# A change to a kernel

A Trainium2 kernel in Tile. Each change is traced through the code before it is run; then its result is given, and at the end why.

## The inputs

From the reference program:

~~~python
D_MODEL = 1024
BATCH = 1
SEQ = 1024
DEPTH = 1
MEM_LEN = 256
FOX_HEAD_DIM = 64
FOX_WIDTH = D_MODEL // 2
FOX_HEADS = FOX_WIDTH // FOX_HEAD_DIM
HGRN_KDIM = 128
HGRN_VDIM = 128
HGRN_WIDTH = D_MODEL - FOX_WIDTH
HGRN_HEADS = HGRN_WIDTH // HGRN_VDIM
IN_COLS = 3 * FOX_WIDTH + FOX_HEADS + 4 * HGRN_WIDTH
XATTN_HEADS = 4
XATTN_HEAD_DIM = D_MODEL // XATTN_HEADS
D_FF = 2816
CONV_WIDTH = 3
Q_BLOCK = 128
HGRN_CHUNK = 64
LN_EPS = 1e-5
RMS_EPS = 1e-6
ALPHA = (2.0 * DEPTH) ** 0.25
BETA = (8.0 * DEPTH) ** -0.25
kernel_name = 'hymba_fox_hgrn2_convffn_deepnorm'
_drawn_inputs = setup_inputs
def setup_inputs(seed: int = 0) -> dict:
    key = jax.random.key(seed)
    ks = jax.random.split(key, 24)
    f32 = jnp.float32
    nrm = lambda k, shp, s: jax.random.normal(k, shp, f32) * s
    d_is = D_MODEL ** -0.5
    col_scale = jnp.concatenate([
        jnp.ones((2 * FOX_WIDTH,), f32), jnp.full((FOX_WIDTH,), BETA, f32),
        jnp.ones((FOX_HEADS + 2 * HGRN_WIDTH,), f32), jnp.full((HGRN_WIDTH,), BETA, f32),
        jnp.ones((HGRN_WIDTH,), f32)])
    kv_scale = jnp.concatenate([jnp.ones((D_MODEL,), f32), jnp.full((D_MODEL,), BETA, f32)])
    return {
        'x': nrm(ks[0], (BATCH, SEQ, D_MODEL), 1.0),
        'mem': nrm(ks[1], (BATCH, MEM_LEN, D_MODEL), 1.0),
        'w_in': nrm(ks[2], (DEPTH, D_MODEL, IN_COLS), d_is) * col_scale,
        'b_fox_f': jax.random.uniform(ks[3], (DEPTH, FOX_HEADS), f32, 1.0, 4.0),
        'hgrn_lb_logits': nrm(ks[4], (DEPTH + 1, HGRN_WIDTH), 0.5),
        'hgrn_norm_g': 1.0 + nrm(ks[5], (DEPTH, HGRN_WIDTH), 0.02),
        'w_out': nrm(ks[6], (DEPTH, D_MODEL, D_MODEL), d_is * BETA),
        'ln1_g': 1.0 + nrm(ks[7], (DEPTH, D_MODEL), 0.02),
        'ln1_b': nrm(ks[8], (DEPTH, D_MODEL), 0.02),
        'xa_wq': nrm(ks[9], (DEPTH, D_MODEL, D_MODEL), d_is),
        'xa_wkv': nrm(ks[10], (DEPTH, D_MODEL, 2 * D_MODEL), d_is) * kv_scale,
        'xa_wo': nrm(ks[11], (DEPTH, D_MODEL, D_MODEL), d_is * BETA),
        'ln2_g': 1.0 + nrm(ks[12], (DEPTH, D_MODEL), 0.02),
        'ln2_b': nrm(ks[13], (DEPTH, D_MODEL), 0.02),
        'ffn_w_up': nrm(ks[14], (DEPTH, D_MODEL, 2 * D_FF), d_is),
        'ffn_conv_w': nrm(ks[15], (DEPTH, CONV_WIDTH, 2 * D_FF), CONV_WIDTH ** -0.5),
        'ffn_conv_b': nrm(ks[16], (DEPTH, 2 * D_FF), 0.02),
        'ffn_w_down': nrm(ks[17], (DEPTH, D_FF, D_MODEL), D_FF ** -0.5 * BETA),
        'ln3_g': 1.0 + nrm(ks[18], (DEPTH, D_MODEL), 0.02),
        'ln3_b': nrm(ks[19], (DEPTH, D_MODEL), 0.02),
    }
def setup_inputs(seed=0):
    import zlib
    import numpy as np
    out = dict(_drawn_inputs(seed))
    spreads = {}
    factors = {'hgrn_norm_g': 21.463,
     'ln1_g': 2.74,
     'ln1_b': 2.898,
     'ln2_g': 2.772,
     'ffn_conv_b': 6.77,
     'ln3_g': 8.447,
     'ln3_b': 8.259,
     'ln2_b': 6.306}
    for name, (base, spread) in spreads.items():
        noise = np.random.default_rng([zlib.crc32(name.encode()), seed]).standard_normal(out[name].shape)
        drawn = base * np.exp(spread * noise) if base else spread * noise
        out[name] = __import__('jax').numpy.asarray(drawn.astype(out[name].dtype))
    for name, factor in factors.items():
        out[name] = (out[name] * factor).astype(out[name].dtype)
    return out
~~~

## The kernel

This version passes the check below.

~~~python
import math
from contextlib import ExitStack
from itertools import chain, islice
import concourse.bass as bass
import concourse.tile as tile
from concourse import mybir
from concourse.masks import make_identity
from concourse._compat import with_exitstack
F32 = mybir.dt.float32
F32R = mybir.dt.float32r
U8 = mybir.dt.uint8
AF = mybir.ActivationFunctionType
ALU = mybir.AluOpType
P = 128
S = 1024
D = 1024
ALPHA = 2.0 ** 0.25
LN_EPS = 1e-5
RMS_EPS = 1e-6
FAR = 1e30
D_FF = 2816
NF = D_FF // P
NSLOT = 47
FOX_RING, LAST_RING = 10, 10
HP = 0
WT = [1.6, 2.6, 3.6, 4.6]
WRING = 4
KV1, KV2 = 2, 2
WO0 = -8.0
H0R, HR, FR, KR, XR = 1.8, 1.1, 1.25, 1.6, 1.5
PV = "t"
C_FQ, C_FK, C_FV, C_FF = 0, 512, 1024, 1536
C_HQ, C_HF, C_HI, C_HG = 1544, 2056, 2568, 3080
class Slots:
    def __init__(self, pool, n):
        self.pool = pool
        self.free_list = list(range(n))
        self.where = {}
        self.count = 0
    def get(self, shape, dtype=F32, name="t"):
        i = self.free_list.pop(0)
        self.count += 1
        t = self.pool.tile(shape, dtype, tag=f"slot{i}", name=f"{name}_{self.count}", bufs=1)
        self.where[id(t)] = (i, t)
        return t
    def reserve(self, n):
        sub = Slots(self.pool, 0)
        sub.free_list = [self.free_list.pop(0) for _ in range(n)]
        sub.count = 100000 + self.count * 100
        return sub
    def give_back(self, sub):
        assert not sub.where
        self.free_list += sub.free_list
    def put(self, *tiles):
        for t in tiles:
            i, _ = self.where.pop(id(t))
            self.free_list.append(i)
@with_exitstack
def hybrid_block(ctx: ExitStack, tc: tile.TileContext, x, mem, w_in, b_fox_f, lb_logits, norm_g, w_out,
                 ln1_g, ln1_b, xa_wq, xa_wkv, xa_wo, ln2_g, ln2_b, w_up, conv_w, conv_b, w_down,
                 ln3_g, ln3_b, out):
    nc = tc.nc
    x, mem, w_in, w_out = x[0], mem[0], w_in[0], w_out[0]
    xa_wq, xa_wkv, xa_wo = xa_wq[0], xa_wkv[0], xa_wo[0]
    w_up, conv_w, w_down, out = w_up[0], conv_w[0], w_down[0], out[0]
    const = ctx.enter_context(tc.tile_pool(name="const", bufs=1))
    rawp = ctx.enter_context(tc.tile_pool(name="rawp", bufs=3))
    slotp = ctx.enter_context(tc.tile_pool(name="slotp", bufs=1))
    small = ctx.enter_context(tc.tile_pool(name="small", bufs=4))
    psum = ctx.enter_context(tc.tile_pool(name="psum", bufs=2, space=bass.MemoryType.PSUM))
    dram = ctx.enter_context(tc.tile_pool(name="dram", bufs=1, space=bass.MemoryType.DRAM))
    slots = Slots(slotp, NSLOT)
    get, put = slots.get, slots.put
    wslots = slots.reserve(WRING)
    def bank(tag, shape=(P, 512)):
        if tag == "S" and shape[1] == 512:
            return bank(tag, (P, 1024))[:, :512]
        return psum.tile(list(shape), F32, tag=tag, name=f"ps_{tag}", bufs={"pj": 1, "t": 3, "S": 2}[tag])
    nc.scalar.preload_act_table_set("natural_log_exp_and_others")
    ident = const.tile([P, P], F32, name="ident")
    make_identity(nc, ident)
    tri = const.tile([P, P], F32, name="tri")
    nc.gpsimd.memset(tri, 0.0)
    nc.gpsimd.affine_select(tri, tri, [[-1, P]], ALU.is_ge, FAR, base=0, channel_multiplier=1)
    LEVELS = [64, 32, 16, 8, 4, 2, 1]
    lmask = const.tile([P, 8, 64], U8, name="lmask")
    mtmp = const.tile([P, P], F32, name="mtmp")
    for li, m in enumerate(LEVELS):
        nb = 64 // m
        v = mtmp[:, :64].rearrange("p (b r) -> p b r", r=m)
        nc.gpsimd.memset(mtmp, 1.0)
        nc.gpsimd.affine_select(v, v, [[-2 * m, nb], [0, m]], ALU.is_ge, 0.0, base=0, channel_multiplier=1)
        nc.gpsimd.affine_select(v, v, [[2 * m, nb], [0, m]], ALU.is_ge, 0.0, base=m - 1, channel_multiplier=-1)
        nc.vector.tensor_copy(lmask[:, li, :], mtmp[:, :64])
    imask = const.tile([P, P], U8, name="imask")
    nc.vector.tensor_copy(imask, ident)
    mhalf = const.tile([P, 4], F32, name="mhalf")
    nc.gpsimd.memset(mhalf, -0.5)
    def load_rows_T(dst, parts):
        rows = get([P, P], name="prow")
        n = 0
        for ap in parts:
            nc.gpsimd.dma_start(rows[n:n + ap.shape[0], :], ap)
            n += ap.shape[0]
        ps = bank("t")
        nc.tensor.transpose(ps[:, :n], rows[:n, :], ident[:n, :n])
        nc.vector.tensor_copy(dst, ps[:, :n])
        put(rows)
    x1_dram = dram.tile([S, D], F32, name="x1_dram")
    x2_dram = dram.tile([S, D], F32, name="x2_dram")
    c_dram = dram.tile([8, S], F32, name="c_dram")
    mix_dram = [dram.tile([D, 512], F32, name=f"mix{t}") for t in range(2)]
    att_dram = [dram.tile([D, 512], F32, name=f"att{t}") for t in range(2)]
    def mm(o, l, r, start, stop):
        nc.tensor.matmul(o, l, r, start=start, stop=stop)
    def mm3(o, lh, ll, rh, rl, start, stop):
        mm(o, lh, rh, start, False)
        mm(o, lh, rl, False, False)
        mm(o, ll, rh, False, stop)
    def split(src, h, l, lo="pool"):
        nc.scalar.copy(h, src)
        eng = nc.gpsimd if lo == "pool" else nc.vector
        eng.tensor_tensor(l, src, h.bitcast(F32), ALU.subtract)
    def load_w(ap, col, lo="pool"):
        raw = rawp.tile([P, 8, P], F32, tag="raw", name="raw")
        nc.sync.dma_start(raw, ap[:, col:col + P].rearrange("(k p) c -> p k c", p=P))
        h, l = wslots.get([P, 8, P], F32R, "wh"), wslots.get([P, 8, P], F32R, "wl")
        split(raw, h, l, lo)
        return h, l
    def load_rows(ap, row, lo="pool"):
        raw = rawp.tile([P, D], F32, tag="raw", name="raw")
        nc.sync.dma_start(raw, ap[row:row + P, :])
        h, l = get([P, D], F32R, "wh"), get([P, D], F32R, "wl")
        split(raw, h, l, lo)
        return h, l
    def new_xT():
        return [[[get([P, 2, 512], F32R, "xT") for _ in range(2)] for _ in range(4)] for _ in range(2)]
    def transpose_tile(nat, st, xT):
        half, c = divmod(st, 4)
        for q in range(2):
            ps = bank("t")
            for k in range(4):
                kk = 4 * q + k
                nc.tensor.transpose(ps[:, k * P:(k + 1) * P], nat[:, kk * P:(kk + 1) * P], ident)
            for j in range(2):
                h, l = xT[half][2 * q + j]
                src = ps[:, j * 256:(j + 1) * 256].rearrange("p (k s) -> p k s", k=2)
                cs = slice(c * P, (c + 1) * P)
                nc.scalar.copy(h[:, :, cs], src)
                nc.vector.tensor_tensor(l[:, :, cs], src, h[:, :, cs].bitcast(F32), ALU.subtract)
    def xk(xT, half, k):
        h, l = xT[half][k // 2]
        return h[:, k % 2, :], l[:, k % 2, :]
    def proj_half(w, xT, half, ps):
        wh, wl = w
        for k in range(8):
            rh, rl = xk(xT, half, k)
            mm3(ps, wh[:, k, :], wl[:, k, :], rh, rl, k == 0, k == 7)
    class Stream:
        def __init__(self, todo, ahead=1, lo="pool"):
            self.todo, self.ready, self.ahead, self.lo, self.hp = list(todo), [], ahead, lo, 0
        def load(self):
            if self.todo:
                ap, col = self.todo.pop(0)
                with tc.high_priority(offset=self.hp):
                    self.ready.append((col, load_w(ap, col, self.lo)))
                self.hp = HP
        def take(self, col, ahead=None):
            ahead = self.ahead if ahead is None else ahead
            while self.todo and len(self.ready) < 1 + ahead:
                self.load()
            c, w = self.ready.pop(0)
            assert c == col
            return w
    def proj(stream, col, xT, consume, tags=("pj", "pj")):
        wh, wl = w = stream.take(col)
        for half in range(2):
            ps = bank(tags[half])
            for k in range(8):
                rh, rl = xk(xT, half, k)
                mm3(ps, wh[:, k, :], wl[:, k, :], rh, rl, k == 0, k == 7)
                if k < 7:
                    yield 0.65
            consume(half, ps)
            yield 0.65
        wslots.put(*w)
    def interleave(main, filler, rate, due=0.0):
        for weight in main:
            due += rate * weight
            while due > 0.0:
                due -= next(filler, 1e9)
        for _ in filler:
            pass
    def run(steps):
        for _ in steps:
            pass
    def hs(half):
        return slice(half * 512, (half + 1) * 512)
    win = Stream([(w_in, c + h * P) for h in range(4) for c in (C_HF, C_HQ, C_HG)]
                 + [(w_in, c + p * P) for p in range(4) for c in (C_FV, C_FQ, C_FK)])
    win.load()
    xT = new_xT()
    for st in range(8):
        xt = get([P, D], name="x")
        (nc.sync if st % 2 == 0 else nc.scalar).dma_start(xt, x[st * P:(st + 1) * P, :])
        transpose_tile(xt, st, xT)
        put(xt)
    par = const.tile([P, 12], F32, name="par")
    cw = const.tile([P, 3, 2 * NF], F32, name="cw")
    cb = const.tile([P, 2 * NF], F32, name="cb")
    bff = const.tile([8, 1], F32, name="bff")
    with nc.allow_non_contiguous_dma(reason="eight gate biases"):
        nc.gpsimd.dma_start(bff, b_fox_f.rearrange("o h -> h o"))
    load_rows_T(par, [lb_logits[0].rearrange("(h p) -> h p", p=P), lb_logits[1].rearrange("(h p) -> h p", p=P),
                      norm_g[0].rearrange("(h p) -> h p", p=P)])
    lbr = par[:, 0:8].rearrange("p (r h) -> p r h", r=2)
    gn = par[:, 8:12]
    lb = const.tile([P, 4], F32, name="lb")
    oml = const.tile([P, 4], F32, name="oml")
    lmx = const.tile([P, 4], F32, name="lmx")
    le = const.tile([P, 2, 4], F32, name="le")
    nc.vector.tensor_tensor(lmx, lbr[:, 0], lbr[:, 1], ALU.max)
    nc.vector.tensor_tensor(le[:, 0], lbr[:, 0], lmx, ALU.subtract)
    nc.vector.tensor_tensor(le[:, 1], lbr[:, 1], lmx, ALU.subtract)
    nc.scalar.activation(le, le, AF.Exp)
    nc.vector.tensor_tensor(lmx, le[:, 0], le[:, 1], ALU.add)
    nc.vector.reciprocal(lmx, lmx)
    nc.vector.tensor_tensor(lb, le[:, 0], lmx, ALU.mult)
    nc.vector.tensor_scalar(oml, lb, -1.0, 1.0, ALU.mult, ALU.add)
    nc.vector.tensor_scalar(lb, lb, 1e-19, None, ALU.max)
    def log_sig_parts(z, L):
        nc.scalar.activation(L, z, AF.Abs)
        nc.scalar.activation(L, L, AF.Exp, scale=-1.0)
        nc.scalar.activation(L, L, AF.Ln, bias=1.0)
    hv = []
    def hgrn_proj(h, tags=("pj", "pj")):
        z = get([P, S], name="z")
        yield from proj(win, C_HF + h * P, xT, lambda half, ps: nc.scalar.copy(z[:, hs(half)], ps), tags)
        L = get([P, S], name="L")
        lf = get([P, S], name="lf")
        log_sig_parts(z, L)
        nc.vector.scalar_tensor_tensor(lf, z, 0.0, L, ALU.min, ALU.subtract)
        nc.scalar.activation(lf, lf, AF.Exp)
        nc.scalar.activation(lf, lf, AF.Ln, scale=oml[:, h:h + 1], bias=lb[:, h:h + 1])
        k = z
        nc.vector.scalar_tensor_tensor(k, z, 0.0, L, ALU.max, ALU.add)
        nc.scalar.activation(k, k, AF.Exp, scale=-1.0)
        put(L)
        cum = get([P, 8, P], name="cum")
        nc.vector.tensor_tensor_scan(cum.rearrange("p c s -> p (c s)"), creset.rearrange("p c s -> p (c s)"), lf, 0.0,
                                     ALU.mult, ALU.add)
        put(lf)
        q = get([P, S], name="q")
        yield from proj(win, C_HQ + h * P, xT,
                        lambda half, ps: nc.scalar.activation(q[:, hs(half)], ps, AF.Copy, scale=oml[:, h:h + 1]), tags)
        G = get([P, S], name="G")
        yield from proj(win, C_HG + h * P, xT, lambda half, ps: nc.scalar.copy(G[:, hs(half)], ps), tags)
        L = get([P, S], name="L")
        log_sig_parts(G, L)
        nc.vector.scalar_tensor_tensor(L, G, 0.0, L, ALU.min, ALU.subtract)
        nc.scalar.activation(L, L, AF.Exp)
        nc.vector.scalar_tensor_tensor(G, G, gn[:, h:h + 1], L, ALU.mult, ALU.mult)
        put(L)
        heads[h] = k, cum, q, G
    heads = {}
    def hgrn_main(h):
        k, cum, q, G = heads.pop(h)
        cumf = cum.rearrange("p c s -> p (c s)")
        qe = get([P, 8, P], name="qe")
        nc.scalar.activation(qe, cum, AF.Exp)
        nc.vector.tensor_tensor(qe, qe, q.rearrange("p (c s) -> p c s", c=8), ALU.mult)
        ST = get([P, 8, P], name="ST")
        nc.gpsimd.memset(ST, 0.0)
        for li, m in enumerate(LEVELS):
            nb = S // (2 * m)
            X = get([P, S], name="X")
            Xv = X.rearrange("p (b t m) -> p b t m", t=2, m=m)
            cv = cumf.rearrange("p (b t m) -> p b t m", t=2, m=m)
            kv_ = k.rearrange("p (b t m) -> p b t m", t=2, m=m)
            qv = q.rearrange("p (b t m) -> p b t m", t=2, m=m)
            mid = cv[:, :, 0, m - 1:m].to_broadcast([P, nb, m])
            nc.vector.tensor_tensor(Xv[:, :, 1, :], cv[:, :, 1, :], mid, ALU.subtract)
            if m > 1:
                nc.vector.tensor_tensor(Xv[:, :, 0, :], mid, cv[:, :, 0, :], ALU.subtract)
                nc.scalar.activation(X, X, AF.Exp)
                nc.vector.tensor_tensor(Xv[:, :, 0, :], Xv[:, :, 0, :], kv_[:, :, 0, :], ALU.mult)
            else:
                nc.scalar.activation(Xv[:, :, 1, :], Xv[:, :, 1, :], AF.Exp)
            nc.vector.tensor_tensor(Xv[:, :, 1, :], Xv[:, :, 1, :], qv[:, :, 1, :], ALU.mult)
            lhs = X if m > 1 else k
            ps = bank("t")
            nbc = 64 // m
            for c in range(8):
                mm(ps[:, c * 64:(c + 1) * 64].rearrange("p (b m) -> p b m", m=m), lhs[:, c * P:(c + 1) * P],
                   Xv[:, c * nbc:(c + 1) * nbc, 1, :], True, True)
                yield 3.0 / 8
            dst = ST.rearrange("p c (b t m) -> p c b t m", t=2, m=m)
            nc.vector.copy_predicated(
                dst[:, :, :, 1, :],
                lmask[:, li, :].rearrange("p (b m) -> p b m", m=m).unsqueeze(1).to_broadcast([P, 8, nbc, m]),
                ps.rearrange("p (c b m) -> p c b m", c=8, m=m))
            put(X)
        ps = bank("S", (P, 1024))
        for c in range(8):
            mm(ps[:, c * P:(c + 1) * P], k[:, c * P:(c + 1) * P], q[:, c * P:(c + 1) * P], True, True)
        nc.vector.copy_predicated(ST, imask[:, None, :].to_broadcast([P, 8, P]),
                                  ps.rearrange("p (c t) -> p c t", c=8))
        put(q)
        yield 2.0
        kd = get([P, 8, P], name="kd")
        nc.vector.tensor_tensor(kd, cum[:, :, P - 1:P].to_broadcast([P, 8, P]), cum, ALU.subtract)
        nc.scalar.activation(kd, kd, AF.Exp)
        nc.vector.tensor_tensor(kd, kd, k.rearrange("p (c s) -> p c s", c=8), ALU.mult)
        el = small.tile([P, 8], F32, tag="el", name="el", bufs=2)
        nc.scalar.activation(el, cum[:, :, P - 1], AF.Exp)
        kdT = get([P, 8, P], name="kdT")
        for b in range(2):
            ps = bank("t")
            for c in range(4):
                nc.tensor.transpose(ps[:, c * P:(c + 1) * P], kd[:, 4 * b + c, :], ident)
            nc.scalar.copy(kdT[:, 4 * b:4 * b + 4, :].rearrange("p c s -> p (c s)"), ps)
        put(kd)
        state = get([P, 8, P], name="state")
        for b in range(2):
            ps = bank("S", (P, 1024))
            for c in range(4 * b, min(4 * b + 4, 7)):
                mm(ps[:, (c % 4) * P:(c % 4 + 1) * P], kdT[:, c, :], hv[h][:, c, :], True, True)
            for c in range(4 * b, min(4 * b + 4, 7)):
                src = ps[:, (c % 4) * P:(c % 4 + 1) * P]
                if c == 0:
                    nc.vector.tensor_copy(state[:, 1, :], src)
                else:
                    nc.vector.scalar_tensor_tensor(state[:, c + 1, :], state[:, c, :], el[:, c:c + 1], src,
                                                   ALU.mult, ALU.add)
        put(kdT, k, cum)
        yield 4.0
        for b in range(2):
            ps = bank("S", (P, 1024))
            on = get([P, 2, 4, P], name="on")
            ss = small.tile([P, 4], F32, tag="ss", name="ss")
            for c in range(4):
                cc = 4 * b + c
                o = ps[:, c * P:(c + 1) * P]
                mm(o, ST[:, cc, :], hv[h][:, cc, :], True, cc == 0)
                if cc:
                    mm(o, qe[:, cc, :], state[:, cc, :], False, True)
                nc.scalar.activation(on[:, 0, c, :], o, AF.Square, accum_out=ss[:, c:c + 1])
            rs = small.tile([P, 4], F32, tag="rs", name="rs")
            nc.gpsimd.tensor_scalar(rs, ss, 1.0 / P, RMS_EPS, ALU.mult, ALU.add)
            nc.gpsimd.tensor_tensor(rs, rs, mhalf, ALU.pow)
            nc.vector.tensor_tensor(on[:, 1], ps[:, :512].rearrange("p (c v) -> p c v", c=4),
                                    rs.unsqueeze(2).to_broadcast([P, 4, P]), ALU.mult)
            pt = bank("t")
            for c in range(4):
                nc.tensor.transpose(pt[:, c * P:(c + 1) * P], on[:, 1, c, :], ident)
            om = on[:, 0].rearrange("p c s -> p (c s)")
            nc.vector.tensor_tensor(om, pt, G[:, hs(b)], ALU.mult)
            nc.sync.dma_start(mix_dram[b][(4 + h) * P:(5 + h) * P, :], om)
            put(on)
            yield 2.5
        put(ST, qe, state, G, hv[h])
    creset = get([P, 8, P], F32, name="creset")
    nc.gpsimd.memset(creset, 1.0)
    nc.gpsimd.memset(creset[:, :, 0:1], 0.0)
    def forget_gates():
        wff = rawp.tile([P, 8, 8], F32, tag="wff", name="wff", bufs=1)
        with nc.allow_non_contiguous_dma(reason="eight gate columns"):
            nc.gpsimd.dma_start(wff, w_in[:, C_FF:C_FF + 8].rearrange("(k p) c -> p k c", p=P))
        wf = get([P, 8, P], F32R, "wf")
        nc.vector.memset(wf.bitcast(F32), 0.0)
        nc.scalar.copy(wf[:, :, 0:8], wff)
        nc.vector.tensor_tensor(wf[:, :, 32:40], wff, wf[:, :, 0:8].bitcast(F32), ALU.subtract)
        ff = get([8, S], name="ff")
        fe = get([8, S], name="fe")
        for half in range(2):
            ps = bank("pj")
            for k in range(8):
                rh, rl = xk(xT, half, k)
                mm(ps, wf[:, k, :], rh, k == 0, False)
                mm(ps, wf[:, k, :], rl, False, k == 7)
            nc.scalar.copy(fe[:, hs(half)], ps[32:40, :])
            nc.vector.scalar_tensor_tensor(ff[:, hs(half)], ps[0:8, :], bff, fe[:, hs(half)], ALU.add, ALU.add)
            yield 3.5
        put(wf)
        fu = get([8, S], name="fu")
        fl = get([8, S], name="fl")
        nc.scalar.activation(fe, ff, AF.Abs)
        nc.scalar.activation(fe, fe, AF.Exp, scale=-1.0)
        nc.vector.tensor_scalar(fu, fe, 1.0, None, ALU.add)
        nc.scalar.activation(fl, fu, AF.Ln)
        nc.vector.scalar_tensor_tensor(fe, fu, -1.0, fe, ALU.add, ALU.subtract)
        nc.scalar.activation(fu, fl, AF.Exp, scale=-1.0)
        nc.vector.tensor_tensor(fe, fe, fu, ALU.mult)
        nc.vector.tensor_tensor(fl, fl, fe, ALU.subtract)
        nc.vector.scalar_tensor_tensor(fl, ff, 0.0, fl, ALU.min, ALU.subtract)
        nc.vector.memset(fe, -1.0)
        nc.vector.memset(fu, 1.0)
        nc.vector.tensor_tensor_scan(fe, fu, fl, 0.0, ALU.mult, ALU.add)
        nc.gpsimd.dma_start(c_dram, fe)
        put(ff, fe, fu, fl)
    def hgrn_values():
        hv.extend(get([P, 8, P], name="hv") for _ in range(4))
        wv = []
        for kq in range(4):
            raws = []
            for k in (2 * kq, 2 * kq + 1):
                raw = rawp.tile([P, 512], F32, tag="raw", name="raw")
                nc.sync.dma_start(raw, w_in[k * P:(k + 1) * P, C_HI:C_HI + 512])
                t = get([P, 2, 512], F32R, "wv")
                split(raw, t[:, 0], t[:, 1])
                wv.append(t)
        for st in range(8):
            half, c = divmod(st, 4)
            ps = bank("S" if st % 2 else "pj")
            for k in range(8):
                lh, ll = xk(xT, half, k)
                cs = slice(c * P, (c + 1) * P)
                mm3(ps, lh[:, cs], ll[:, cs], wv[k][:, 0], wv[k][:, 1], k == 0, k == 7)
            for h in range(4):
                nc.scalar.copy(hv[h][:, st, :], ps[:, h * P:(h + 1) * P])
            yield 5.2
        put(*wv)
    half_rows = [slice(0, 64), slice(64, 128)]
    def decay(head):
        t = slots.get([P, S], name="cbc")
        nc.sync.dma_start(t, c_dram[head:head + 1, :].to_broadcast([P, S]))
        return t
    def fox_proj(p):
        vT = get([P, S], name="vT")
        yield from proj(win, C_FV + p * P, xT, lambda half, ps: nc.scalar.copy(vT[:, hs(half)], ps))
        V = [get([P, 8, P], F32R, "V") for _ in range(2)]
        for b in range(2):
            ps = bank("t")
            for c in range(4):
                st = 4 * b + c
                nc.tensor.transpose(ps[:, c * P:(c + 1) * P], vT[:, st * P:(st + 1) * P], ident)
            pv = ps.rearrange("p (c e) -> p c e", c=4)
            for j in range(2):
                vh = V[j][:, 4 * b:4 * b + 4, 64 * j:64 * j + 64]
                vl = V[j][:, 4 * b:4 * b + 4, 64 - 64 * j:128 - 64 * j]
                nc.scalar.copy(vh, pv[:, :, 64 * j:64 * j + 64])
                nc.vector.tensor_tensor(vl, pv[:, :, 64 * j:64 * j + 64], vh.bitcast(F32), ALU.subtract)
        put(vT)
        Q = [get([P, S], F32R, "Q") for _ in range(2)]
        def take_q(half, ps):
            for j in range(2):
                me, ot = half_rows[j], half_rows[1 - j]
                nc.scalar.activation(Q[j][me, hs(half)], ps[me, :], AF.Copy, scale=-0.125)
                nc.vector.scalar_tensor_tensor(Q[j][ot, hs(half)], ps[me, :], -0.125,
                                               Q[j][me, hs(half)].bitcast(F32), ALU.mult, ALU.subtract)
        yield from proj(win, C_FQ + p * P, xT, take_q)
        cbc = [decay(2 * p)] + ([decay(2 * p + 1)] if p == 3 else [])
        KH = [get([P, S], F32R, "KH") for _ in range(2)]
        KL = [get([P, S], F32R, "KL") for _ in range(2)]
        def take_k(half, ps):
            for j in range(2):
                me, ot = half_rows[j], half_rows[1 - j]
                cs = hs(half)
                nc.scalar.copy(KH[j][me, cs], ps[me, :])
                nc.vector.tensor_tensor(KL[j][me, cs], ps[me, :], KH[j][me, cs].bitcast(F32), ALU.subtract)
                nc.sync.dma_start(KH[j][ot, cs].bitcast(F32), KH[j][me, cs].bitcast(F32))
                nc.sync.dma_start(KL[j][ot, cs].bitcast(F32), KL[j][me, cs].bitcast(F32))
        yield from proj(win, C_FK + p * P, xT, take_k)
        pairs[p] = V, Q, KH, KL, cbc
    pairs = {}
    def fox_attend(p, by_head=True):
        V, Q, KH, KL, cbc = pairs.pop(p)
        om = slots.get([P, S], name="om")
        ring = slots.reserve(FOX_RING if by_head else LAST_RING)
        get, put = ring.get, ring.put
        def attend(j, jq, cbc):
            me, ot = half_rows[j], half_rows[1 - j]
            pr = []
            for i in (2 * jq, 2 * jq + 1):
                n = (i + 1) * P
                ps = bank("S", (P, 1024))
                for o in range(0, n, 512):
                    w = max(256, min(512, n - o))
                    lhs = Q[j][:, i * P:(i + 1) * P]
                    mm(ps[:, o:o + w], lhs, KH[j][:, o:o + w], True, False)
                    mm(ps[:, o:o + w], lhs, KL[j][:, o:o + w], False, True)
                pt = get([P, S], name="p")
                mx = small.tile([P, 4], F32, tag="mx", name="mx")
                dg = slice(i * P, n)
                cdg = small.tile([P, P], F32, tag="cdg", name="cdg", bufs=2)
                nc.gpsimd.tensor_tensor(cdg, cbc[:, dg], tri, ALU.add)
                nc.vector.tensor_tensor_reduce(pt[:, dg], ps[:, dg], cdg, 1.0, 3e38,
                                               ALU.add, ALU.min, mx[:, 0:1])
                m = mx[:, 0:1]
                if i:
                    nc.vector.tensor_tensor_reduce(pt[:, :i * P], ps[:, :i * P], cbc[:, :i * P], 1.0, m,
                                                   ALU.add, ALU.min, mx[:, 1:2])
                    m = mx[:, 1:2]
                nc.scalar.activation(pt[:, :n], pt[:, :n], AF.Exp, scale=-1.0, bias=m, accum_out=mx[:, 3:4])
                rs = small.tile([P, 1], F32, tag="rs1", name="rs1")
                nc.vector.reciprocal(rs, mx[:, 3:4])
                nc.vector.tensor_scalar(pt[:, :n], pt[:, :n], rs, None, ALU.mult)
                if i % 2 == 0:
                    nc.gpsimd.memset(pt[:, n:n + P], 0.0)
                pr.append(pt)
            PT = []
            for kk in range(jq + 1):
                tp = bank("t")
                for kt in range(2):
                    for a in range(2):
                        c = 2 * kk + kt
                        nc.tensor.transpose(tp[:, (2 * kt + a) * P:(2 * kt + a + 1) * P],
                                            pr[a][:, c * P:(c + 1) * P], ident)
                t = get([P, 2, 512], F32R, "PT")
                nc.scalar.copy(t[:, 0], tp)
                nc.vector.tensor_tensor(t[:, 1], tp, t[:, 0].bitcast(F32), ALU.subtract)
                PT.append(t)
            put(*pr)
            po = bank(PV)
            for kt in range(2 * jq + 2):
                for hl in range(2):
                    mm(po[:, :256], V[j][:, kt, :], PT[kt // 2][:, hl, (kt % 2) * 256:(kt % 2) * 256 + 256],
                       kt == 0 and hl == 0, kt == 2 * jq + 1 and hl == 1)
            put(*PT)
            qs = slice(jq * 256, jq * 256 + 256)
            nc.scalar.copy(om[me, qs], po[ot, :256])
            nc.vector.tensor_tensor(om[me, qs], po[me, :256], om[me, qs], ALU.add)
        if by_head:
            for j in range(2):
                for jq in range(4):
                    attend(j, jq, cbc[j])
                    if jq == 1 and j == 0:
                        cbc.append(decay(2 * p + 1))
                    yield WT[jq]
                slots.put(cbc[j], Q[j], KH[j], KL[j], V[j])
            for t in range(2):
                nc.sync.dma_start(mix_dram[t][p * P:(p + 1) * P, :], om[:, hs(t)])
        else:
            for jq in range(4):
                for j in range(2):
                    attend(j, jq, cbc[j])
                    yield WT[jq]
                if jq % 2:
                    nc.sync.dma_start(mix_dram[jq // 2][p * P:(p + 1) * P, :], om[:, hs(jq // 2)])
            slots.put(*cbc, *Q, *KH, *KL, *V)
        slots.give_back(ring)
        slots.put(om)
    wxa = Stream([(xa_wkv, c * P) for c in range(16)] + [(xa_wq, c * P) for c in range(8)])
    KT, VM, wout, wo = [], [], [], []
    def memory_kv():
        mT = [[get([P, 4, 256], F32R, "mT") for _ in range(2)] for _ in range(2)]
        for mt, mn in enumerate(mems):
            for q in range(2):
                ps = bank("t")
                for k in range(4):
                    nc.tensor.transpose(ps[:, k * P:(k + 1) * P], mn[:, (4 * q + k) * P:(4 * q + k + 1) * P], ident)
                src = ps.rearrange("p (k s) -> p k s", k=4)
                h, l = (t[:, :, mt * P:(mt + 1) * P] for t in mT[q])
                nc.scalar.copy(h, src)
                nc.vector.tensor_tensor(l, src, h.bitcast(F32), ALU.subtract)
            put(mn)
            yield 1.0
        KT.extend([get([P, 4, 256], F32R, "KT") for _ in range(2)] for _ in range(2))
        VM.extend([get([P, 2, 512], F32R, "VM") for _ in range(2)] for _ in range(2))
        for c in range(16):
            wh, wl = wxa.take(c * P)
            ps = bank("S" if c % 2 and c >= KV1 else "pj")
            for k in range(8):
                mm3(ps[:, :256], wh[:, k, :], wl[:, k, :], mT[k // 4][0][:, k % 4, :], mT[k // 4][1][:, k % 4, :],
                    k == 0, k == 7)
            wslots.put(wh, wl)
            q, r = divmod(c % 8, 4)
            if c < 8:
                h, l = KT[q][0][:, r, :], KT[q][1][:, r, :]
                nc.scalar.copy(h, ps[:, :256])
                nc.vector.tensor_tensor(l, ps[:, :256], h.bitcast(F32), ALU.subtract)
            else:
                vt = small.tile([P, 256], F32, tag="vt", name="vt", bufs=2)
                nc.scalar.copy(vt, ps[:, :256])
                tp = bank("t")
                for mt in range(2):
                    nc.tensor.transpose(tp[:, mt * P:(mt + 1) * P], vt[:, mt * P:(mt + 1) * P], ident)
                src = tp[:, :256].rearrange("p (m c) -> p m c", m=2)
                h, l = (t[:, :, r * P:(r + 1) * P] for t in VM[q])
                nc.scalar.copy(h, src)
                nc.vector.tensor_tensor(l, src, h.bitcast(F32), ALU.subtract)
            yield 2.8
        put(*[t for p in mT for t in p])
    def out_rows(weight, w, n=8):
        for _ in range(n):
            w.append(load_rows(weight, len(w) * P, "dve"))
    def drop(xTh):
        for pair in xTh:
            put(*pair)
    run(hgrn_proj(0, ("pj", "S")))
    interleave(hgrn_main(0), chain(forget_gates(), hgrn_values(), hgrn_proj(1)), H0R)
    for h in range(1, 4):
        interleave(hgrn_main(h), hgrn_proj(h + 1) if h < 3 else fox_proj(0), HR)
    put(creset)
    for p in range(3):
        interleave(fox_attend(p), fox_proj(p + 1), FR)
    drop(xT[0])
    drop(xT[1])
    mems = [get([P, D], name="mem") for _ in range(2)]
    for mt in range(2):
        nc.sync.dma_start(mems[mt], mem[mt * P:(mt + 1) * P, :])
    kv = memory_kv()
    interleave(fox_attend(3, by_head=False), islice(kv, KV1 + 2), KR)
    for i, _ in enumerate(kv):
        if len(wout) < 8 and i % KV2 == 0:
            out_rows(w_out, wout, 1)
    out_rows(w_out, wout, 8 - len(wout))
    def load_gb(g, b):
        gt, bt = get([P, D], name="g"), get([P, D], name="b")
        nc.scalar.dma_start(gt, g.to_broadcast([P, D]))
        nc.scalar.dma_start(bt, b.to_broadcast([P, D]))
        return gt, bt
    def layer_norm(y, g, b, scale="dve", add="dve"):
        st = small.tile([P, 2, 6], F32, tag="bn", name="bn")
        mv = small.tile([P, 4], F32, tag="mv", name="mv")
        for j in range(2):
            nc.vector.bn_stats(st[:, j, :], y[:, hs(j)])
        nc.vector.bn_aggr(mv[:, 0:2], st)
        nc.gpsimd.tensor_scalar(mv[:, 2:3], mv[:, 1:2], LN_EPS, None, ALU.add)
        nc.gpsimd.tensor_tensor(mv[:, 2:3], mv[:, 2:3], mhalf[:, 0:1], ALU.pow)
        if scale == "act":
            nc.vector.scalar_tensor_tensor(mv[:, 3:4], mv[:, 0:1], -1.0, mv[:, 2:3], ALU.mult, ALU.mult)
            nc.scalar.activation(y, y, AF.Identity, scale=mv[:, 2:3], bias=mv[:, 3:4])
        else:
            nc.vector.tensor_scalar(y, y, mv[:, 0:1], mv[:, 2:3], ALU.subtract, ALU.mult)
        nc.vector.tensor_tensor(y, y, g, ALU.mult)
        (nc.gpsimd if add == "pool" else nc.vector).tensor_tensor(y, y, b, ALU.add)
    def natural_proj(src, w, residual, g, b, store, xo):
        gb = load_gb(g, b)
        kept = []
        def prep(st):
            half, c = divmod(st, 4)
            h, l = get([P, 8, P], F32R, "mh"), get([P, 8, P], F32R, "ml")
            m = get([P, 8, P], name="m")
            nc.sync.dma_start(m, src[half].rearrange("(k p) s -> p k s", p=P)[:, :, c * P:(c + 1) * P])
            split(m, h, l, "dve")
            put(m)
            y = get([P, D], name="y")
            nc.sync.dma_start(y, residual[st * P:(st + 1) * P, :])
            return h, l, y
        def new_half():
            return [[get([P, 2, 512], F32R, "xT") for _ in range(2)] for _ in range(4)]
        nxt = prep(0)
        for st in range(8):
            h, l, y = nxt
            ps = bank("S", (P, 1024))
            for n in range(2):
                for k in range(8):
                    mm3(ps[:, hs(n)], h[:, k, :], l[:, k, :], w[k][0][:, hs(n)], w[k][1][:, hs(n)], k == 0, k == 7)
                nc.vector.scalar_tensor_tensor(y[:, hs(n)], y[:, hs(n)], ALPHA, ps[:, hs(n)], ALU.mult, ALU.add)
                if n == 0:
                    yield 5.2
            put(h, l)
            if st < 7:
                nxt = prep(st + 1)
            layer_norm(y, *gb)
            nc.scalar.dma_start(store[st * P:(st + 1) * P, :], y)
            kept.append((st, y))
            yield 5.2
            if st == 1:
                xo[0] = new_half()
            if st == 7:
                put(*[t for p in w for t in p])
                put(*gb)
                xo[1] = new_half()
            if st in (1, 2, 3, 7):
                for i, yt in kept:
                    transpose_tile(yt, i, xo)
                    put(yt)
                kept.clear()
    xT = [None, None]
    run(natural_proj(mix_dram, wout, x, ln1_g, ln1_b, x1_dram, xT))
    def xa_proj(h):
        qt = [[get([P, S], F32R, "q") for _ in range(2)] for _ in range(2)]
        ws = [wxa.take((2 * h + j) * P, 1 - j) for j in range(2)]
        for half in range(2):
            for j in range(2):
                ps = bank("pj")
                proj_half(ws[j], xT, half, ps)
                qh, ql = (t[:, hs(half)] for t in qt[j])
                nc.scalar.activation(qh, ps, AF.Copy, scale=-1.0 / 16)
                nc.vector.scalar_tensor_tensor(ql, ps, -1.0 / 16, qh.bitcast(F32), ALU.mult, ALU.subtract)
                qts[h] = qt
                if half:
                    wslots.put(*ws[j])
                yield 5.2
    qts = {}
    def xa_attend(h, quarters=range(4)):
        qt = qts[h]
        for jq in quarters:
            ps = bank("S", (P, 1024))
            lg = ps[:, :512].rearrange("p (a m) -> p a m", a=2)
            for a in range(2):
                qs = slice((2 * jq + a) * P, (2 * jq + a + 1) * P)
                for j in range(2):
                    c = 2 * h + j
                    mm3(lg[:, a, :], qt[j][0][:, qs], qt[j][1][:, qs], KT[c // 4][0][:, c % 4, :],
                        KT[c // 4][1][:, c % 4, :], j == 0, j == 1)
            mx = small.tile([P, 8], F32, tag="mx2", name="mx2")
            nc.vector.tensor_reduce(mx[:, 2:4], lg, mybir.AxisListType.X, ALU.min)
            pt = get([P, 2, 256], name="p")
            for a in range(2):
                nc.scalar.activation(pt[:, a, :], lg[:, a, :], AF.Exp, scale=-1.0, bias=mx[:, 2 + a:3 + a],
                                     accum_out=mx[:, 4 + a:5 + a])
            nc.vector.reciprocal(mx[:, 6:8], mx[:, 4:6])
            for a in range(2):
                nc.vector.tensor_scalar(pt[:, a, :], pt[:, a, :], mx[:, 6 + a:7 + a], None, ALU.mult)
            tp = bank("t")
            for mt in range(2):
                for a in range(2):
                    nc.tensor.transpose(tp[:, (2 * mt + a) * P:(2 * mt + a + 1) * P],
                                        pt[:, a, mt * P:(mt + 1) * P], ident)
            put(pt)
            t = get([P, 2, 512], F32R, "PT")
            nc.scalar.copy(t[:, 0], tp)
            nc.vector.tensor_tensor(t[:, 1], tp, t[:, 0].bitcast(F32), ALU.subtract)
            po = bank(PV)
            for j in range(2):
                c = 2 * h + j
                cs = slice((c % 4) * P, (c % 4 + 1) * P)
                for mt in range(2):
                    ms = slice(mt * 256, mt * 256 + 256)
                    mm3(po[:, j * 256:(j + 1) * 256], VM[c // 4][0][:, mt, cs], VM[c // 4][1][:, mt, cs],
                        t[:, 0, ms], t[:, 1, ms], mt == 0, mt == 1)
            put(t)
            qs = slice((2 * jq % 4) * P, (2 * jq % 4) * P + 256)
            if jq % 2 == 0:
                om = get([P, 2, 512], name="om")
            nc.scalar.copy(om[:, :, qs], po.rearrange("p (j q) -> p j q", j=2))
            if jq % 2:
                nc.sync.dma_start(att_dram[jq // 2][2 * h * P:(2 * h + 2) * P, :].rearrange("(j p) s -> p j s", p=P), om)
                put(om)
            yield 3.6
        if jq == 3:
            put(*[t for p in qt for t in p])
    run(xa_proj(0))
    interleave(xa_attend(0), xa_proj(1), XR)
    rest = xa_proj(3)
    interleave(xa_attend(1), chain(xa_proj(2), islice(rest, 2)), XR)
    drop(xT[0])
    out_rows(xa_wo, wo, 4)
    interleave(chain(xa_attend(2, (0, 1)), xa_attend(3, (0, 1))), rest, 0.75)
    drop(xT[1])
    out_rows(xa_wo, wo, 4)
    xT2 = [None, None]
    ln2 = natural_proj(att_dram, wo, x1_dram, ln2_g, ln2_b, x2_dram, xT2)
    interleave(chain(xa_attend(2, (2, 3)), xa_attend(3, (2, 3))), islice(ln2, 4), 1.0, WO0)
    for t in KT + VM:
        put(*t)
    run(ln2)
    xT = xT2
    rw = lambda ap: ap.rearrange("(c p) -> c p", p=P)
    load_rows_T(cw[:, 0:2, :].rearrange("p j c -> p (j c)"), [rw(conv_w[0]), rw(conv_w[1])])
    load_rows_T(cw[:, 2, :], [rw(conv_w[2])])
    load_rows_T(cb, [rw(conv_b[0])])
    acc = [get([P, D], name="acc") for _ in range(8)]
    def up_chunk(col, f):
        w = wup.take(col)
        ps = bank("S", (P, 1024))
        for half in range(2):
            proj_half(w, xT, half, ps[:, hs(half)])
        wslots.put(*w)
        y = get([P, S], name="u")
        nc.scalar.activation(y, ps, AF.Identity, scale=cw[:, 2, f:f + 1], bias=cb[:, f:f + 1])
        nc.vector.scalar_tensor_tensor(y[:, 1:], ps[:, :S - 1], cw[:, 1, f:f + 1], y[:, 1:], ALU.mult, ALU.add)
        nc.vector.scalar_tensor_tensor(y[:, 2:], ps[:, :S - 2], cw[:, 0, f:f + 1], y[:, 2:], ALU.mult, ALU.add)
        return y
    wup = Stream([(w_up, j * D_FF + f * P) for f in range(NF) for j in range(2)])
    sizes = [2] * 9 + [4]
    for gi, G in enumerate(sizes):
        g0 = sum(sizes[:gi])
        hid, wd = [], []
        for f in range(g0, g0 + G):
            ya = up_chunk(f * P, f)
            yg = up_chunk(D_FF + f * P, NF + f)
            nc.scalar.activation(yg, yg, AF.Silu)
            nc.vector.tensor_tensor(ya, ya, yg, ALU.mult)
            put(yg)
            h, l = get([P, S], F32R, "hh"), get([P, S], F32R, "hl")
            split(ya, h, l, "dve")
            put(ya)
            hid.append((h, l))
            wd.append(load_rows(w_down, f * P))
        last = gi == len(sizes) - 1
        if last:
            put(*[t for a in xT for b in a for t in b])
            gb = load_gb(ln3_g, ln3_b)
        for st in range(8):
            ss = slice(st * P, (st + 1) * P)
            a_ = acc[st]
            if g0 == 0:
                xr = get([P, D], name="xr")
                nc.sync.dma_start(xr, x2_dram[ss, :])
            for n, tag in ((0, "pj" if st % 2 else "t"), (1, "t")):
                ps = bank(tag)
                for i in range(G):
                    mm3(ps, hid[i][0][:, ss], hid[i][1][:, ss], wd[i][0][:, hs(n)], wd[i][1][:, hs(n)],
                        i == 0, i == G - 1)
                if g0 == 0:
                    nc.vector.scalar_tensor_tensor(a_[:, hs(n)], xr[:, hs(n)], ALPHA, ps, ALU.mult, ALU.add)
                else:
                    nc.vector.tensor_tensor(a_[:, hs(n)], a_[:, hs(n)], ps, ALU.add)
            if g0 == 0:
                put(xr)
            if last:
                layer_norm(a_, *gb, scale="act", add="pool" if st < 6 else "dve")
                nc.sync.dma_start(out[ss, :], a_)
        put(*[t for p in hid + wd for t in p])
_INS = ['x', 'mem', 'w_in', 'b_fox_f', 'hgrn_lb_logits', 'hgrn_norm_g', 'w_out', 'ln1_g', 'ln1_b',
        'xa_wq', 'xa_wkv', 'xa_wo', 'ln2_g', 'ln2_b', 'ffn_w_up', 'ffn_conv_w', 'ffn_conv_b',
        'ffn_w_down', 'ln3_g', 'ln3_b']
_OUTS = [((1, 1024, 1024), 'float32')]
def kernel(**inputs):
    import numpy as _np
    import concourse.bacc as _bacc
    import concourse.tile as _tile
    from concourse import mybir as _mybir
    from concourse.bass_utils import run_bass_kernel_spmd as _run
    nc = _bacc.Bacc("TRN2", target_bir_lowering=False, num_devices=1)
    arrays, args = {}, []
    for name in _INS:
        a = _np.ascontiguousarray(inputs[name])
        arrays[f"in_{name}_dram"] = a
        args.append(nc.dram_tensor(f"in_{name}_dram", a.shape, _mybir.dt.from_np(a.dtype), kind="ExternalInput").ap())
    for i, (shape, dtype) in enumerate(_OUTS):
        dt = _mybir.dt.from_np(_np.dtype(dtype))
        args.append(nc.dram_tensor(f"out_{i}_dram", shape, dt, kind="ExternalOutput").ap())
    with _tile.TileContext(nc, schedule_with_timeline_sim=True) as tc:
        hybrid_block(tc, *args)
    r = _run(nc, [arrays], core_ids=[0])
    return r.results[0]["out_0_dram"]
~~~

## The check

Each version is built for the chip and then run in the instruction-level simulator with its race detector on. The run must end, and the outputs must be finite and agree with the reference within bounds. A version can fail by a data race, a semaphore race, a deadlock, NaN or inf, wrong values, a read of memory that it has not written, or a refusal by the build. The simulator fills memory that was never written with NaN and refuses most reads of bytes that still belong to an earlier tile. Tile gives a tile its slot at its first write; tiles of one tag take their slots in the order in which the code first writes them, while other ready work may be reordered; a deadlock over slots is found when the kernel is built.

## Change 1, to the kernel above

~~~diff
--- before.py
+++ after.py
@@ -27,7 +27,7 @@
 WRING = 4
 KV1, KV2 = 2, 2
 WO0 = -8.0
-H0R, HR, FR, KR, XR = 1.8, 1.1, 1.25, 1.6, 1.5
+H0R, HR, FR, KR, XR = 1.6, 1.1, 1.25, 1.6, 1.5
 PV = "t"
 C_FQ, C_FK, C_FV, C_FF = 0, 512, 1024, 1536
 C_HQ, C_HF, C_HI, C_HG = 1544, 2056, 2568, 3080
@@ -82,7 +82,7 @@
     tri = const.tile([P, P], F32, name="tri")
     nc.gpsimd.memset(tri, 0.0)
     nc.gpsimd.affine_select(tri, tri, [[-1, P]], ALU.is_ge, FAR, base=0, channel_multiplier=1)
-    LEVELS = [64, 32, 16, 8, 4, 2, 1]
+    LEVELS = [64, 32, 16, 8, 4, 2]
     lmask = const.tile([P, 8, 64], U8, name="lmask")
     mtmp = const.tile([P, P], F32, name="mtmp")
     for li, m in enumerate(LEVELS):
@@ -92,8 +92,13 @@
         nc.gpsimd.affine_select(v, v, [[-2 * m, nb], [0, m]], ALU.is_ge, 0.0, base=0, channel_multiplier=1)
         nc.gpsimd.affine_select(v, v, [[2 * m, nb], [0, m]], ALU.is_ge, 0.0, base=m - 1, channel_multiplier=-1)
         nc.vector.tensor_copy(lmask[:, li, :], mtmp[:, :64])
-    imask = const.tile([P, P], U8, name="imask")
-    nc.vector.tensor_copy(imask, ident)
+    pmask = const.tile([P, P], U8, name="pmask")
+    v = mtmp.rearrange("p (b r) -> p b r", r=2)
+    nc.gpsimd.memset(mtmp, 1.0)
+    nc.gpsimd.affine_select(v, v, [[-2, 64], [0, 2]], ALU.is_ge, 0.0, base=0, channel_multiplier=1)
+    nc.gpsimd.affine_select(v, v, [[2, 64], [0, 2]], ALU.is_ge, 0.0, base=1, channel_multiplier=-1)
+    nc.gpsimd.affine_select(mtmp, mtmp, [[1, P]], ALU.is_ge, 0.0, base=0, channel_multiplier=-1)
+    nc.vector.tensor_copy(pmask, mtmp)
     mhalf = const.tile([P, 4], F32, name="mhalf")
     nc.gpsimd.memset(mhalf, -0.5)
     def load_rows_T(dst, parts):
@@ -198,11 +203,12 @@
         return slice(half * 512, (half + 1) * 512)
     win = Stream([(w_in, c + h * P) for h in range(4) for c in (C_HF, C_HQ, C_HG)]
                  + [(w_in, c + p * P) for p in range(4) for c in (C_FV, C_FQ, C_FK)])
-    win.load()
     xT = new_xT()
     for st in range(8):
         xt = get([P, D], name="x")
-        (nc.sync if st % 2 == 0 else nc.scalar).dma_start(xt, x[st * P:(st + 1) * P, :])
+        nc.sync.dma_start(xt, x[st * P:(st + 1) * P, :])
+        if st == 0:
+            win.load()
         transpose_tile(xt, st, xT)
         put(xt)
     par = const.tile([P, 12], F32, name="par")
@@ -280,18 +286,14 @@
             qv = q.rearrange("p (b t m) -> p b t m", t=2, m=m)
             mid = cv[:, :, 0, m - 1:m].to_broadcast([P, nb, m])
             nc.vector.tensor_tensor(Xv[:, :, 1, :], cv[:, :, 1, :], mid, ALU.subtract)
-            if m > 1:
-                nc.vector.tensor_tensor(Xv[:, :, 0, :], mid, cv[:, :, 0, :], ALU.subtract)
-                nc.scalar.activation(X, X, AF.Exp)
-                nc.vector.tensor_tensor(Xv[:, :, 0, :], Xv[:, :, 0, :], kv_[:, :, 0, :], ALU.mult)
-            else:
-                nc.scalar.activation(Xv[:, :, 1, :], Xv[:, :, 1, :], AF.Exp)
+            nc.vector.tensor_tensor(Xv[:, :, 0, :], mid, cv[:, :, 0, :], ALU.subtract)
+            nc.scalar.activation(X, X, AF.Exp)
+            nc.vector.tensor_tensor(Xv[:, :, 0, :], Xv[:, :, 0, :], kv_[:, :, 0, :], ALU.mult)
             nc.vector.tensor_tensor(Xv[:, :, 1, :], Xv[:, :, 1, :], qv[:, :, 1, :], ALU.mult)
-            lhs = X if m > 1 else k
             ps = bank("t")
             nbc = 64 // m
             for c in range(8):
-                mm(ps[:, c * 64:(c + 1) * 64].rearrange("p (b m) -> p b m", m=m), lhs[:, c * P:(c + 1) * P],
+                mm(ps[:, c * 64:(c + 1) * 64].rearrange("p (b m) -> p b m", m=m), X[:, c * P:(c + 1) * P],
                    Xv[:, c * nbc:(c + 1) * nbc, 1, :], True, True)
                 yield 3.0 / 8
             dst = ST.rearrange("p c (b t m) -> p c b t m", t=2, m=m)
@@ -300,17 +302,26 @@
                 lmask[:, li, :].rearrange("p (b m) -> p b m", m=m).unsqueeze(1).to_broadcast([P, 8, nbc, m]),
                 ps.rearrange("p (c b m) -> p c b m", c=8, m=m))
             put(X)
-        ps = bank("S", (P, 1024))
-        for c in range(8):
-            mm(ps[:, c * P:(c + 1) * P], k[:, c * P:(c + 1) * P], q[:, c * P:(c + 1) * P], True, True)
-        nc.vector.copy_predicated(ST, imask[:, None, :].to_broadcast([P, 8, P]),
-                                  ps.rearrange("p (c t) -> p c t", c=8))
-        put(q)
-        yield 2.0
         kd = get([P, 8, P], name="kd")
         nc.vector.tensor_tensor(kd, cum[:, :, P - 1:P].to_broadcast([P, 8, P]), cum, ALU.subtract)
         nc.scalar.activation(kd, kd, AF.Exp)
         nc.vector.tensor_tensor(kd, kd, k.rearrange("p (c s) -> p c s", c=8), ALU.mult)
+        X = get([P, S], name="X")
+        xd, xr = X[:, 0:512], X[:, 512:1024]
+        even, odd = slice(0, None, 2), slice(1, None, 2)
+        nc.vector.tensor_tensor(xd, cumf[:, odd], cumf[:, even], ALU.subtract)
+        nc.scalar.activation(xd, xd, AF.Exp)
+        nc.vector.reciprocal(xr, xd)
+        nc.vector.tensor_tensor(q[:, odd], q[:, odd], xd, ALU.mult)
+        nc.vector.tensor_tensor(k[:, odd], k[:, odd], xr, ALU.mult)
+        put(X)
+        ps = bank("S", (P, 1024))
+        for c in range(8):
+            mm(ps[:, c * P:(c + 1) * P], k[:, c * P:(c + 1) * P], q[:, c * P:(c + 1) * P], True, True)
+        nc.vector.copy_predicated(ST, pmask[:, None, :].to_broadcast([P, 8, P]),
+                                  ps.rearrange("p (c t) -> p c t", c=8))
+        put(q)
+        yield 2.0
         el = small.tile([P, 8], F32, tag="el", name="el", bufs=2)
         nc.scalar.activation(el, cum[:, :, P - 1], AF.Exp)
         kdT = get([P, 8, P], name="kdT")
~~~

### Trace

1. The hunks, in order.
 - `H0R` goes from 1.8 to 1.6. It is the rate at which filler is traced beside `hgrn_main(0)`.
 - `LEVELS` loses its entry 1, so `lmask` gets six planes, not seven.
 - `imask` becomes `pmask` [P,P] U8, built in `mtmp` with three selects.
 - `win.load()` moves after the first x DMA, and all x DMAs go on sync.
 - The level body loses its `m > 1` branches, and `lhs` becomes `X`.
 - The diagonal block moves after the `kd` computation. It gains a slot tile `X` holding `xd` and `xr`, scales the odd columns of `q` and `k` in place, and then fills `ps` (tag "S", [P,1024]) and copies it under `pmask`.

2. Mask. Does `pmask` select the right entries? With partition s and column t = 2b + r, the first two selects keep s >= 2b and s <= 2b + 1. The third keeps t - s >= 0. For b = 0 the kept entries are (0,0), (0,1) and (1,1). For b = 63 they are (126,126), (126,127) and (127,127). Levels 64 down to 2 cover everything across pairs. `mtmp` is a single tile rewritten in place, ordered by Tile through its accesses. The mask is right.

3. Arithmetic. The wanted (even, odd) entry is k_e · q_o · exp(cum_o - cum_e). The code gives `q[:, odd] * xd` against an unscaled even `k`, so it matches. Entry (odd, odd) is k_o/xd · q_o·xd, which cancels up to rounding. Could `xr` overflow? `lb` is clamped by `ALU.max` with 1e-19, so a log forget is at least about -43.7, `xd` at least about 1e-19, and `xr` at most about 1e19. The products stay finite in fp32, and unselected ones are dropped by `copy_predicated`. No pair crosses a chunk, since chunks have 128 columns.

4. In-place updates. Who reads `k` and `q` after the scaling? `qe` took `q` at the start of `hgrn_main`, all levels ran before, and `kd` multiplies by `k` before the scaling lines. After it only the eight diagonal matmuls read them, then `put(q)` and later `put(kdT, k, cum)`. Tile orders these as write-after-read. `xr` is written by `reciprocal` before it is read; both halves of `X` have their writers.

5. Engines and operands. The strided `tensor_tensor` inputs are step-2 fp32 SBUF views starting at partition 0, and the 4-byte offset of `odd` is aligned as the Trainium skill's SBUF page asks. The `ps` read is one PSUM input. Each matmul writes 128 columns, and four of them fill one 2 KiB bank. Each is a single group with start True, so bits cleared by a later group do no harm. This closes.

6. Slots. The peak of `hgrn_main` rises to eight tiles: `k`, `cum`, `q`, `G`, `qe`, `ST`, `kd`, `X`. With 43 slots after the weight ring, the worst moment in head 0 is xT 16 + creset 1 + 8 + hv 4 + wv 8 = 37. In head 3 with `fox_proj(0)` it is at most 16 + 1 + 8 + 1 + 9 = 35. The free list does not run dry.

7. `win.load()`. It still precedes the first `win.take`, and it uses the reserved ring: two slots there, then two more at the first take, which makes four. The moved x DMAs only change queue. No fault.

8. Now the pacing. Are the `hv` planes written in code order before `hgrn_main(0)` reads them? `interleave` adds `rate * weight` per main yield and advances the filler `while due > 0.0`. The filler is `chain(forget_gates(), hgrn_values(), hgrn_proj(1))`. `forget_gates` yields 3.5 twice, 7.0 in total. `hgrn_values` yields 5.2 after each `st`, having written `hv[h][:, st, :]` for all four heads. So after n value yields, planes 0 to n-1 are written, and the consumed weight is 7 + 5.2n.

9. The passing code as a control. Its main yields before the state section are 7 levels × 8 × 3/8 = 21, plus 2.0, so 23. At 1.8 that is 41.4. The filler advances while the consumed weight is below 41.4: n = 6 gives 38.2, so one more runs and n = 7 gives 43.4. Planes 0 to 6 are written. The state loops run c over 0..3 and 4..6 with `mm(..., kdT[:, c, :], hv[h][:, c, :], ...)`, so exactly planes 0 to 6 are needed. After `yield 4.0` the total is 48.6, above 43.4, so plane 7 is also written before the output loops. This fits the passing result with no plane to spare.

10. The changed code. The yields before the state section are 6 × 3.0 = 18, plus the `yield 2.0` that still stands before `el`, so 20. At 1.6 that is 32.0. Consumed weight at n = 4 is 7 + 20.8 = 27.8, below 32, so one more runs; n = 5 gives 33.0, and the loop stops. Planes 0 to 4 are written when the state section is traced.

11. Trips of the state loop. With b = 0, c = 0..3 reads planes 0..3, all written. With b = 1, c = 4 reads plane 4, written. c = 5 reads `hv[0][:, 5, :]`, which no instruction has yet written in code order, and c = 6 reads plane 6 likewise. Could the scheduler repair this by running the later `nc.scalar.copy(hv[h][:, st, :], ...)` first? The read precedes the write in the traced program, so Tile sees a write-after-read and holds the copy behind the matmul. The slot bytes there are either untouched or left by an earlier tile.

12. Does a later place fail too? After `yield 4.0` the total is 38.4, so n = 7 (38.2 is below it). After the b = 0 output yield of 2.5 it is 42.4, still n = 7. The b = 1 loop then reads plane 7 through `hv[h][:, cc, :]` with cc = 7, also unwritten.

13. Later heads are unaffected, since the filler is drained by `for _ in filler` at the end of head 0. The mask, algebra, slots and queues all hold. The fault that remains is fixed when the program is traced and so holds on every schedule: the head-0 state matmuls for chunks 5 and 6 read value planes before anything writes them. The forecast is a refused or NaN-filled read of unwritten memory, met at that matmul.

Verdict before the run: it reads memory that it has not written, or goes out of bounds (chance of passing: 3 in 100).

### Result

The version read memory that it had not written, or went out of bounds.

~~~text
RuntimeError: Attempt to read data for sbuf tensor hv_43_623 (id: 75) accessed memory that's uninitialized
~~~

## Trying a fix

Step 11 found this fault, on the pacing of steps 8 to 10. The refused tensor `hv_43_623` is one of the tiles named "hv", whose later planes head 0 reads too early. Seven planes need `20 * H0R` above 38.2, so a rate above 1.91; the old 1.8 gives only 36.0.

~~~diff
--- before.py
+++ after.py
@@ -28,5 +28,5 @@
 KV1, KV2 = 2, 2
 WO0 = -8.0
-H0R, HR, FR, KR, XR = 1.6, 1.1, 1.25, 1.6, 1.5
+H0R, HR, FR, KR, XR = 2.1, 1.1, 1.25, 1.6, 1.5
 PV = "t"
 C_FQ, C_FK, C_FV, C_FF = 0, 512, 1024, 1536
~~~

At 2.1 the filler is due 42.0 before the state section, above 38.2, so planes 0 to 6 are written first. After `yield 4.0` it is due 50.4, above 43.4, so plane 7 precedes its reader. `hgrn_proj(1)` starts slightly earlier, but only after `put(*wv)` frees eight slots. The slot count stays below 43. What remains is the accuracy of the reciprocal scaling and the new mask, which the first failure hid; both look sound. Chance of passing: 89 in 100.

The patched version passed the check.

The pass confirms that raising the rate removes the early reads and that no second fault shows in the simulator; it settles nothing about the chip. The patch cures the fault. It gives up the lowered `H0R`, which was only part of the fault: with the level dropped, the old 1.8 falls short too, so the rate is raised above it. It keeps the dropped level, the mask, the reciprocal scaling and the moved loads. The forecast's 42.0 and 50.4 recount. The message names a tile of the "hv" family but no plane.

## Why change 1 failed

`interleave` fixes at trace time which filler is written before each piece of `hgrn_main(0)`, and Tile orders conflicting accesses as the code traces them, so a read traced first precedes its writer. Before the change 41.4 due, against the 38.2 that plane 6 needs, protected the state loop. By counting `get` calls, `hv_43` is `hv[0]`, head 0's. On a chip the result would be wrong too: those matmuls would multiply whatever bytes the slot held.

The trace in hindsight. Steps 8 to 11 decided it, and their counts hold. Step 12's second early read, plane 7 in the last output loop, is absent from the patched version: seven planes are written before the state loop, with 43.4 consumed against 42.0 due, and the eighth after `yield 4.0`. The pass also bears out steps 2, 3 and 6, as the patched version keeps the new mask, the reciprocal scaling and the extra slot tile. Not run: by the same count, either the dropped level alone (36.0, six planes) or the lower rate alone (36.8, six planes) would already fall short of seven.

To carry over. When a change removes yields from a main stream or lowers an interleave rate, recompute rate times yielded weight at each read of a tile the filler writes, and compare it with the filler weight that must be consumed before that plane is written.
